# A change to a kernel

A Trainium2 kernel in raw Bass. Each change is traced through the code before it is run; then its result is given, and at the end why.

## The inputs

From the reference program:

~~~python
D_MODEL = 1024
BATCH = 1
SEQ = 512
DEPTH = 2
N_MIXERS = 2
HEAD_DIM = 64
ROPE_THETA = 10000.0
NORM_EPS = 1e-6
NSA_HEADS = 16
NSA_KV_HEADS = 4
CMP_LEN = 32
CMP_STRIDE = 16
CMP_HIDDEN = 256
SLC_LEN = 64
SLC_TOPK = 16
WIN_LEN = 512
FORCE_BONUS = 1e4
SLC_Q_CHUNK = 16
NSA_IN_DIM = NSA_HEADS * HEAD_DIM + 6 * NSA_KV_HEADS * HEAD_DIM + 3 * NSA_HEADS
SWA_HEADS = 16
SWA_KV_HEADS = 2
SWA_WINDOW = 128
SWA_IN_DIM = SWA_HEADS * HEAD_DIM + 2 * SWA_KV_HEADS * HEAD_DIM
Q_BLOCK = 128
D_FF = 2816
CONV_WIDTH = 3
N_A = (DEPTH + 1) // 2
N_B = DEPTH // 2
N_MIXERS_2 = 4
ROPE_THETA_2 = 500000.0
LN_EPS = 1e-5
RMS_EPS = 1e-6
MAX_POS_OFFSET = 4096
DIFF_HEADS = 8
DIFF_HEAD_DIM = 64
FOX_HEADS = 16
FOX_HEAD_DIM = 64
MLA_HEADS = 16
MLA_NOPE = 64
MLA_ROPE = 32
MLA_V = 64
MLA_Q_RANK = 384
MLA_KV_RANK = 256
MOBA_HEADS = 16
MOBA_HEAD_DIM = 64
MOBA_BLOCK = 256
MOBA_TOPK = 3
MOBA_Q_CHUNK = 32
PARTIAL_ROT = 64 // 4
DEEPNORM_ALPHA = (2 * DEPTH) ** 0.25
def setup_inputs(seed=0):
    out = dict(first_inputs(seed))
    for name, value in second_inputs(seed + 1).items():
        if name != "x":
            out[name + "_2"] = value
    return out
def setup_inputs(seed=0):
    import zlib
    import numpy as np
    out = dict(_drawn_inputs(seed))
    spreads = {}
    factors = {'nsa_cmp_pe': 5.905,
     'nsa_gate_b': 3.392,
     'swa_sinks': 2.851,
     'ffn_conv_b': 3.724,
     'norm_mix': 5.32,
     'norm_final': 2.709,
     'diff_lambda_q1_2': 200.0,
     'diff_lambda_q2_2': 8.0,
     'diff_lambda_k2_2': 8.0,
     'diff_subln_g_2': 117.378,
     'ffn_conv_b_2': 8.0,
     'swa_b_o': 8.0,
     'diff_lambda_k1_2': 8.0}
    for name, (base, spread) in spreads.items():
        noise = np.random.default_rng([zlib.crc32(name.encode()), seed]).standard_normal(out[name].shape)
        drawn = base * np.exp(spread * noise) if base else spread * noise
        out[name] = __import__('jax').numpy.asarray(drawn.astype(out[name].dtype))
    for name, factor in factors.items():
        out[name] = (out[name] * factor).astype(out[name].dtype)
    return out
~~~

## The kernel

This version passes the check below. Parts that the changes do not touch are left out, as marked.

~~~python
from contextlib import ExitStack
import numpy as np
import concourse.bass as bass
from concourse import mybir
F32 = mybir.dt.float32
F32R = mybir.dt.float32r
I32 = mybir.dt.int32
ALU = mybir.AluOpType
ACT = mybir.ActivationFunctionType
AX = mybir.AxisListType
P = 128
S = 512
D = 1024
KT = D // P
QT = S // P
# ... lines 16 to 18 left out
FT = FF // P
NCMP = 32
GROUPS = 4
CT = 8
# ... lines 23 to 31 left out
OUT_TILES, GU_TILES, DN_CHUNKS = 8, 2 * FT, FT * KT // CT
# ... lines 33 to 44 left out
NORMS = [("rms", MIX, None), ("rms", FFN, None), ("rms", MIX + 1, None), ("rms", FFN + 1, None),
# ... lines 46 to 49 left out
SC_HALF_PI, SC_BIAS, SC_SINK, SC_LAM, SC_GAIN, SC_EPS, SC_ONE = 0, 1, 9, 25, 32, 34, 36
CAUSAL = dict(
    k0=[0, 0, 0, 0], w=[128, 256, 384, 512], off=[0, 128, 384, 768],
# ... lines 53 to 55 left out
SLIDING = dict(
    k0=[0, 0, 128, 256], w=[128, 256, 256, 256], off=[0, 128, 384, 640],
# ... lines 58 to 71 left out
def chunk_at(kind, part, y=0):
# ... lines 73 to 80 left out
        before = next(z for z in range(8) if sum(CMP_AFTER[:z + 1]) > y)
# ... lines 82 to 88 left out
def proj_bank(x):
    return 6 + x % 2
def bank_at(kind, part, y=0):
    return proj_bank([x for x in ORDER[kind] if x[0] != "cmp"].index((part, y)))
# ... lines 93 to 98 left out
def before(name, kind):
    return sum(TOTALS[name][:LAYERS.index(kind)])
# ... lines 101 to 103 left out
    for kind in LAYERS:
# ... lines 105 to 127 left out
def four_layers(nc, x_in, stream, params, consts, positions, out, forget_rows):
    layers = plan()
    with ExitStack() as ctx:
        def sb(name, shape, dt=F32):
            return ctx.enter_context(nc.sbuf_tensor(name, shape, dt))
        def sem(name):
            return ctx.enter_context(nc.semaphore(name))
        X = sb("X", [P, KT * S])
# ... lines 136 to 142 left out
        WK = sb("WK", [P, 6, S])
# ... lines 144 to 148 left out
        ONE_F = sb("ONE_F", [P, P])
        PR = sb("PR", [P, PARAM_N])
        ST = sb("ST", [P, 5, QT])
        SD = sb("SD", [P, 2, 8 * QT])
        SC = sb("SC", [P, 38])
        GT = sb("GT", [P, 48 * QT])
        NM = sb("NM", [P, 2, 4])
        SM = sb("SM", [P, 2, 4])
# ... lines 157 to 180 left out
        FRH = at("FRH", o + 51200, S, F32R, 16)
        FRL = at("FRL", o + 56320, S, F32R, 16)
# ... lines 183 to 208 left out
        PS = ctx.enter_context(nc.psum_tensor("PS", [P, 8, S], F32))
# ... lines 210 to 217 left out
        chunk_split = sem("chunk_split")
        chunk_used = sem("chunk_used")
        x_updated = sem("x_updated")
        consts_ready = sem("consts_ready")
        angles_ready = sem("angles_ready")
        tables_ready = sem("tables_ready")
# ... lines 224 to 235 stand in the diff
        normed = sem("normed")
        h_hi = sem("h_hi")
# ... lines 238 to 252 left out
        mv_lo = sem("mv_lo")
        padded = sem("padded")
        m_scores = sem("m_scores")
        m_max = sem("m_max")
        m_probs = sem("m_probs")
# ... lines 258 to 267 left out
        out_lo = sem("out_lo")
        forget_read = sem("forget_read")
        forget_act = sem("forget_act")
        forget_dve = sem("forget_dve")
# ... lines 272 to 308 left out
        def tile(buf, t, off=0, n=S, p0=0, p1=P):
            if isinstance(t, int):
                return buf[p0:p1, t * S + off:t * S + off + n]
            return buf[p0:p1, bass.ds(t * S + off, n)]
# ... lines 313 to 316 left out
        class Steps:
            def __init__(self, eng, done):
                self.eng, self.done, self.base, self.k, self.i, self.per = eng, done, 0, 0, None, 0
            def sig(self, ins):
                ins.then_inc(self.done, 1)
                self.k += 1
            def wait(self):
                here = self.base + self.k
                self.eng.wait_ge(self.done, here if self.i is None else self.i * self.per + here)
            def link(self, ins):
                self.sig(ins)
                self.wait()
# ... lines 329 to 337 left out
        def _(sp):
# ... lines 339 to 371 left out
            for t in range(KT):
                sp.wait_ge(normed, 3 * KT + t + 1)
                sp.dma_start(out[:, t * S:(t + 1) * S], tile(X, t)).then_inc(out_landed, 16)
            sp.wait_ge(out_landed, 16 * KT)
        @block.gpsimd
        def _(pool):
            pool.wait_ge(ones_ready, 1)
            def split_one(c, i=0):
# ... lines 380 to 384 left out
                pool.tensor_scalar(hi[:, 32:], raw[:, w, 32:], 1.0, 1.0, ALU.mult, ALU.mult).then_inc(chunk_hi, 1)
                pool.wait_ge(chunk_hi, i * SLOTS + (c + 1))
                pool.tensor_tensor(WL[:, w], raw[:, w], hi.bitcast(F32), ALU.subtract
                                   ).then_inc(chunk_split, 1)
            def split(c, end):
                loops = (end - c) // SLOTS
                if loops > 1:
                    with pool.Fori(0, loops) as i:
                        for y in range(SLOTS):
                            split_one(c + y, i)
                    c += loops * SLOTS
                for c in range(c, end):
                    split_one(c)
# ... lines 398 to 402 left out
            def merged(n, q):
# ... lines 404 to 406 left out
                def scale(m, b):
# ... lines 408 to 413 left out
                def k_rest(u, c):
                    y = u % 2
                    pool.wait_ge(chunk_split, c)
                    pool.wait_ge(k_hi, before("k_hi", kind) + u + 1)
                    pool.tensor_tensor(MKL[0:HD, y, 0], RQ[0:HD, 1], MKH[0:HD, y, 0].bitcast(F32), ALU.subtract)
                    pool.tensor_tensor(MKL[HD:P, y, 1], RQ[HD:P, 1], MKH[HD:P, y, 1].bitcast(F32), ALU.subtract
                                       ).then_inc(k_lo, 1)
                    pool.wait_ge(k_lo, before("k_lo", kind) + u + 1)
                def out_rest(t):
                    pool.wait_ge(out_hi, before("out_hi", kind) + t + 1)
                    pool.tensor_tensor(tile(HL, t), O[:, t], tile(HH, t).bitcast(F32), ALU.subtract
                                       ).then_inc(out_lo, 1)
                split(q["proj_chunk"] + 3, c - 1)
                if kind == "diff":
                    k_rest(0, c - 1)
                split(c - 1, c)
# ... lines 430 to 443 stand in the diff
                        split(min(c + 1, last), min(c + 2, last))
                        if u < 7:
                            k_rest(u + 1, min(c + 2, last))
                    split(min(c + 2, last), min(c + 3, last))
                    c += 3
                if kind == "diff":
                    for t in range(1, 8, 2):
                        pool.wait_ge(post_hi, t + 1)
                        pool.tensor_tensor(tile(HL, t), WK[:, 4 + t % 2], tile(HH, t).bitcast(F32), ALU.subtract
# ... lines 453 to 455 left out
            def grouped(n, q):
# ... lines 457 to 459 left out
                def scale(m):
# ... lines 461 to 471 left out
                def out_rest(t):
                    pool.wait_ge(out_hi, before("out_hi", kind) + t + 1)
                    pool.tensor_tensor(tile(HL, t), O[:, t], tile(HH, t).bitcast(F32), ALU.subtract
                                       ).then_inc(out_lo, 1)
# ... lines 476 to 498 left out
            split(done, N_CHUNKS)
        @block.tensor
        def _(pe):
            def products(w, to, his, los, n_k=CT, start=True, stop=True, k0=0):
                for k in range(n_k):
                    h = WH[:, w, (k0 + k) * P:(k0 + k + 1) * P]
                    l = WL[:, w, (k0 + k) * P:(k0 + k + 1) * P]
                    pe.matmul(to, h, his[k], start=start and k == 0, stop=False)
# ... lines 507 to 518 stand in the diff
            def sums(to, squares):
                for b in range(QT):
                    last = pe.matmul(to(b), squares[:, b * P:(b + 1) * P], ONE_F[:, 0:1], start=True, stop=True)
                return last
# ... lines 523 to 526 left out
            def keep_busy(bank, n):
                for _ in range(n):
                    pe.matmul(PS[:, bank, 0:3 * P], IDR[:], MSK[:].rearrange("p a b -> p (a b)"), start=True, stop=True)
            def norm(k):
                ln = NORMS[k][0] == "ln"
# ... lines 532 to 552 stand in the diff
                ns, ng = len(steps), len(shape["groups"])
                def proj(part, y=0, k0=0, k1=CT):
                    c = c0 + chunk_at(kind, part, y)
                    if k0 == 0:
                        pe.wait_ge(chunk_split, c + 1)
                    last = products(c % SLOTS, PS[:, bank_at(kind, part, y)], h_his[k0:k1], h_los[k0:k1], k1 - k0,
                                    k0 == 0, k1 == CT, k0)
                    if k1 == CT:
                        last.then_inc(chunk_used, 1)
                def turn_v(i):
                    pe.wait_ge(mv_out, before("mv_out", kind) + i + 1)
                    if i >= 2:
                        pe.wait_ge(mv_lo, before("mv_lo", kind) + i - 1)
                    for b in range(QT):
                        last = pe.transpose(PS[:, 4 + i % 2, b * P:(b + 1) * P], WK[:, 4 + i % 2, b * P:(b + 1) * P], IDF[:])
                    last.then_inc(mv_turned, 1)
                def compress(j):
# ... lines 570 to 572 left out
                    pe.wait_ge(chunk_split, c + 1)
# ... lines 574 to 592 left out
                def scores(m):
# ... lines 594 to 597 left out
                    for s, places in enumerate(steps):
                        x = ns * m + s
                        if x >= 3:
                            pe.wait_ge(m_probs, before("m_probs", kind) + x - 2)
                        for t, a in places:
                            w, k0 = shape["w"][t], shape["k0"][t]
# ... lines 604 to 661 left out
                def fill(m):
                    u, i = divmod(m, per)
                    if not nsa:
# ... lines 665 to 668 left out
                        k0, k1 = {13: (0, 2), 14: (2, 4), 15: (4, 5), 16: (5, 6), 17: (6, 7)}.get(m, (0, 0))
# ... lines 670 to 688 left out
                    k0, k1 = {31: (0, 3), 32: (3, 5), 33: (5, 7)}.get(m, (0, 0))
# ... lines 690 to 756 left out
            def merged(n, q, k_norm):
                kind, c0 = q["kind"], q["proj_chunk"]
                fox = kind == "fox"
                def proj(x):
                    pe.wait_ge(chunk_split, c0 + x + 1)
                    products((c0 + x) % SLOTS, PS[:, proj_bank(x)], h_his, h_los).then_inc(chunk_used, 1)
                def turn_v(u):
                    x = 3 * u + (3 if fox else 2)
                    pe.wait_ge(mv_out, before("mv_out", kind) + u + 1)
                    for b in range(QT):
                        last = pe.transpose(PS[:, proj_bank(x), b * P:(b + 1) * P], WK[:, 4 + u % 2, b * P:(b + 1) * P],
                                            IDF[:])
                    last.then_inc(mv_turned, 1)
                def scores(m):
# ... lines 771 to 777 left out
                    for step, bank in enumerate(TILES_OF_BANK):
                        if m:
                            pe.wait_ge(m_probs, before("m_probs", kind) + 3 * (m - 1) + step + 1)
# ... lines 781 to 807 left out
                def values(m):
# ... lines 809 to 812 left out
                    if h == 0:
                        pe.wait_ge(mv_lo, before("mv_lo", kind) + u + 1)
                    waited = 0
                    for j, g, place, width in CAUSAL["blocks"]:
# ... lines 817 to 822 left out
                        if fox:
                            pe.matmul(to, MV[:, y, j, h], ph, start=j == 0, stop=False)
                            last = pe.matmul(to, MV[:, y, j, h], plo, start=False, stop=end)
                        else:
                            pe.matmul(to, MV[:, y, j, 0], ph, start=j == 0, stop=False)
                            pe.matmul(to, MV[:, y, j, 0], plo, start=False, stop=False)
# ... lines 829 to 841 stand in the diff
                            pe.wait_ge(k_lo, before("k_lo", kind) + u + 1)
# ... lines 843 to 848 stand in the diff
                        if more:
# ... lines 850 to 855 stand in the diff
                        turn(2 * u, (2,))
                        if more:
                            pe.wait_ge(q_lo, before("q_lo", kind) + u + 2)
                            proj(3 * u + 6)
# ... lines 860 to 873 stand in the diff
                for u in range(8):
                    more = u < 7
                    if more:
# ... lines 877 to 883 left out
                    if more:
                        pe.wait_ge(mv_lo, before("mv_lo", kind) + u + 1)
# ... lines 886 to 895 left out
                for t in range(8):
                    pe.wait_ge(post_sq, t + 1)
                    sums(lambda b: PS[:, 4, QT * t + b:QT * t + b + 1], WK[:, t % 2]).then_inc(post_sum, 1)
                keep_busy(7, 8)
                for t in range(8):
                    pe.wait_ge(post_diag, t + 1)
                    if t >= 2:
                        pe.wait_ge(post_out, t - 1)
# ... lines 904 to 915 stand in the diff
                c = q["gu_chunk"]
                def pair(f, i, j):
                    for y in range(2):
                        pe.wait_ge(chunk_split, i * 4 + (c + 2 * f + y + 1))
# ... lines 920 to 924 left out
                first_two(c, h_wait(2 * n + 1))
                if n:
                    pe.wait_ge(gated, n * FT)
                for y in range(2, 4):
                    pe.wait_ge(chunk_split, c + y + 1)
# ... lines 930 to 935 left out
                for half in range(2):
# ... lines 937 to 939 left out
                    def down_last(kk):
                        pe.wait_ge(chunk_split, c + kk + 1)
# ... lines 942 to 949 left out
                    def down(kk, i, start, stop):
                        pe.wait_ge(chunk_split, i * 4 + (c + kk + 1))
# ... lines 952 to 980 left out
        def _(act):
            own = Steps(act, act_step)
            def norm(k):
                kind, gain, bias = NORMS[k]
                act.preload_act_table(ACT.Sqrt)
                for t in range(KT):
                    if k == 0:
                        act.wait_ge(x_landed[t // 2], 16)
# ... lines 989 to 1002 stand in the diff
                        return
                    if kind == "ln":
                        act.wait_ge(normed, KT * (k - 5) + t + 1)
                    act.activation(tile(HH, t), normalised(k, t), ACT.Copy).then_inc(h_hi, 1)
                for t in range(KT):
                    act.wait_ge(scaled_x, KT * k + t + 1)
                    if kind == "ln":
                        act.activation(tile(X, t), WK[:, t % 4], ACT.Identity, scale=param("norms", gain * KT + t),
                                       bias=param("norms", bias * KT + t)).then_inc(normed, 1)
# ... lines 1012 to 1017 left out
            def grouped(n, q):
# ... lines 1019 to 1024 left out
                def evac_k(r, part, y):
# ... lines 1026 to 1030 left out
                    else:
                        act.activation(WK[:, r % 2], bank, ACT.Identity, bias=param("b_qkv", 8)).then_inc(k_out[kind], 1)
                def evac_q(u):
# ... lines 1034 to 1038 left out
                    if nsa:
                        act.activation(WK[:, 0], bank, ACT.Copy, scale=0.125).then_inc(q_out[kind], 1)
# ... lines 1041 to 1053 left out
                def evac_v(i, part, y):
# ... lines 1055 to 1059 left out
                    else:
                        act.activation(WK[:, 4], bank, ACT.Identity, bias=param("b_qkv", 9)).then_inc(mv_out, 1)
# ... lines 1062 to 1070 left out
                def cmp_first():
                    act.wait_ge(cmp_done, 1)
                    act.wait_ge(padded, before("padded", kind) + 1)
# ... lines 1074 to 1080 left out
                def exps(m, s):
                    act.wait_ge(m_max, before("m_max", kind) + ns * m + s + 1)
                    b = m % 2
                    for t, a in steps[s]:
                        w, o = shape["w"][t], shape["off"][t]
                        last = act.activation(GP[:, b, o:o + w], PS[:, (ns * m + s) % 3, a:a + w], ACT.Exp,
                                              bias=NM[:, b, t:t + 1], accum_out=SM[:, b, t:t + 1])
# ... lines 1088 to 1115 left out
                def out_first(t):
                    act.wait_ge(m_out, before("m_out", kind) + 2 * t + 2)
                    act.activation(tile(HH, t), O[:, t], ACT.Copy).then_inc(out_hi, 1)
# ... lines 1119 to 1194 left out
            def merged(n, q):
                kind, c0 = q["kind"], q["proj_chunk"]
                fox = kind == "fox"
# ... lines 1198 to 1204 left out
                def plain_q(u):
                    bank, y = tile_of(3 * u + 1), u % 2
                    act.activation(MQ[0:HD, y, 0], bank[0:HD], ACT.Copy, scale=0.125)
                    act.activation(MQ[HD:P, y, 1], bank[HD:P], ACT.Copy, scale=0.125)
                    act.activation(MQ1[0:HD, y, 0], bank[0:HD], ACT.Copy, scale=0.125)
                    act.activation(MQ1[HD:P, y, 1], bank[HD:P], ACT.Copy, scale=0.125).then_inc(q_hi, 1)
# ... lines 1211 to 1221 left out
                def evac_q(u):
# ... lines 1223 to 1225 left out
                    act.activation(WK[:, 0], bank, ACT.Copy, scale=0.125).then_inc(q_out[kind], 1)
# ... lines 1227 to 1241 left out
                def v_first(u):
                    y = u % 2
                    act.wait_ge(mv_turned, before("mv_turned", kind) + u + 1)
                    bank = PS[:, proj_bank(3 * u + (3 if fox else 2))]
                    if fox:
                        to, src = MV[:, y, :, :, 0:HD], bank.rearrange("p (t h d) -> p t h d", t=QT, h=2)
                    else:
                        to, src = MV[:, y, :, 0], bank.rearrange("p (t d) -> p t d", t=QT)
                    act.activation(to, src, ACT.Copy).then_inc(mv_hi, 1)
                def exps(m, b):
                    for step, bank in enumerate(TILES_OF_BANK):
# ... lines 1253 to 1257 left out
                        last.then_inc(m_probs, 1)
# ... lines 1259 to 1273 left out
                def out_first(t):
                    act.wait_ge(m_out, before("m_out", kind) + 2 * t + 2)
                    act.activation(tile(HH, t), O[:, t], ACT.Copy).then_inc(out_hi, 1)
                if fox:
                    bank = tile_of(0)
                    act.activation(WK[0:16, 0], bank[0:16], ACT.Identity, bias=param("b_f", 0, 1, 0, 16)
                                   ).then_inc(forget_read, 1)
                    plain_q(0)
                    act.wait_ge(forget_dve, 1)
                    own.link(act.activation(WK[0:16, 2], WK[0:16, 1], ACT.Exp, scale=-1.0))
                    act.activation(WK[0:16, 3], WK[0:16, 2], ACT.Ln, bias=1.0).then_inc(forget_act, 1)
                    plain_k(0)
                    act.wait_ge(forget_dve, 2)
                    act.dma_start(forget_rows[0], FRH[:].bitcast(F32)).then_inc(rows_landed, 16)
# ... lines 1288 to 1297 stand in the diff
                            turned_first(2 * u - 1, (2,))
                        exps(2 * u, 0)
                        if more:
                            plain_q(u + 1)
                            load_rows(u + 1)
# ... lines 1303 to 1309 stand in the diff
                        turned_first(2 * u, (2,))
                        if more:
# ... lines 1312 to 1324 stand in the diff
                    return
                act.preload_act_table(ACT.Exp)
# ... lines 1327 to 1329 left out
                act.activation(SC[:, SC_LAM + 2:SC_LAM + 4], SC[:, SC_LAM:SC_LAM + 2], ACT.Exp).then_inc(lam_act, 1)
# ... lines 1331 to 1333 left out
                v_first(0)
                for u in range(8):
                    more = u < 7
# ... lines 1337 to 1356 left out
            def feed_forward(n, q):
                c = q["gu_chunk"]
                act.preload_act_table(ACT.Silu)
                with act.Fori(0, FT // 2) as i:
                    for y in range(2):
# ... lines 1362 to 1364 left out
                        act.activation(WK[:, y], PS[:, 2 * y], ACT.Identity, scale=param("conv", cw + 2),
                                       bias=param("conv", cw + 3)).then_inc(conv_first, 1)
# ... lines 1367 to 1373 left out
            for n, q in enumerate(layers):
# ... lines 1375 to 1384 left out
                if q["kind"] == "diff":
                    act.preload_act_table(ACT.Sqrt)
                    act.wait_ge(m_out, before("m_out", "diff") + 8)
                    for t in range(8):
                        if t >= 2:
                            act.wait_ge(post_sum, t - 1)
                        act.activation(WK[:, t % 2], O[:, t], ACT.Square).then_inc(post_sq, 1)
# ... lines 1392 to 1405 left out
        def _(dve):
# ... lines 1407 to 1409 left out
            def split(src, hi, lo):
                own.link(dve.tensor_copy(hi, src))
                return dve.tensor_tensor(lo, src, hi.bitcast(F32), ALU.subtract)
            def diagonals(to, factors):
# ... lines 1414 to 1463 stand in the diff
                        if t >= 4:
                            dve.wait_ge(h_lo[t % 2], KT // 2 * k + (t - 4) // 2 + 1)
                        dve.scalar_tensor_tensor(out=normalised(k, t), in0=tile(X, t),
                                                 scalar=param("norms", gain * KT + t), in1=PS[:, 3],
                                                 op0=ALU.mult, op1=ALU.mult).then_inc(scaled_x, 1)
                        if t % 2:
                            lo(t - 1)
                if kind == "ln" and k < 8:
                    lo(KT - 2)
            def grouped(n, q):
# ... lines 1474 to 1477 left out
                def pad():
                    dve.memset(GKL[HD:P, 0].bitcast(F32), 0.0)
                    dve.memset(GKL[0:HD, 1].bitcast(F32), 0.0).then_inc(padded, 1)
                    dve.wait_ge(padded, before("padded", kind) + 1)
                def rope(src, to, out_of, done, k):
# ... lines 1483 to 1485 left out
                    own.wait()
                    own.link(dve.tensor_tensor(WK[:, 2], WK[:, 2], RS[:], ALU.mult))
                    dve.tensor_tensor(to, WK[:, 3], WK[:, 2], ALU.add).then_inc(done, 1)
# ... lines 1489 to 1507 left out
                def rest_v(i):
                    dve.wait_ge(mv_hi, before("mv_hi", kind) + i + 1)
                    b, v = divmod(i, 2)
                    dve.tensor_tensor(GV[:, b, :, 2 * v:2 * v + 2, HD:P],
                                      PS[:, 4 + i % 2].rearrange("p (t h d) -> p t h d", t=QT, h=2),
                                      GV[:, b, :, 2 * v:2 * v + 2, 0:HD].bitcast(F32), ALU.subtract).then_inc(mv_lo, 1)
# ... lines 1514 to 1678 left out
            def merged(n, q):
                kind = q["kind"]
                fox = kind == "fox"
                def pad():
                    dve.memset(MKL[HD:P, :, 0].bitcast(F32), 0.0)
                    last = dve.memset(MKL[0:HD, :, 1].bitcast(F32), 0.0)
                    if fox:
                        dve.memset(MQ1[HD:P, :, 0].bitcast(F32), 0.0)
                        own.link(dve.memset(MQ1[0:HD, :, 1].bitcast(F32), 0.0))
# ... lines 1688 to 1706 stand in the diff
                    dve.scalar_tensor_tensor(out=MQ[HD:P, y, 0], in0=bank[0:HD], scalar=0.125,
                                             in1=MQ[0:HD, y, 0].bitcast(F32), op0=ALU.mult, op1=ALU.subtract)
# ... lines 1709 to 1714 stand in the diff
                    dve.tensor_tensor(MKL[0:HD, y, 0], bank[0:HD], MKH[0:HD, y, 0].bitcast(F32), ALU.subtract)
                    dve.tensor_tensor(MKL[HD:P, y, 1], bank[HD:P], MKH[HD:P, y, 1].bitcast(F32), ALU.subtract
                                      ).then_inc(k_lo, 1)
                def rope(u, y, out_of, done):
                    dve.wait_ge(out_of, u + 1)
                    src = WK[:, y]
                    own.sig(dve.tensor_tensor(WK[:, 3], src, RC[:], ALU.mult))
                    own.sig(dve.stream_shuffle(WK[:, 2], src, swap8))
                    own.wait()
                    own.link(dve.tensor_tensor(WK[:, 2], WK[:, 2], RS[:], ALU.mult))
                    dve.tensor_tensor(RQ[:, y], WK[:, 3], WK[:, 2], ALU.add).then_inc(done, 1)
# ... lines 1726 to 1738 left out
                def v_rest(u):
# ... lines 1740 to 1747 left out
                    dve.tensor_tensor(to, src, hi.bitcast(F32), ALU.subtract).then_inc(mv_lo, 1)
# ... lines 1749 to 1755 left out
                def factor(m, b, done):
                    dve.wait_ge(m_probs, before("m_probs", kind) + 3 * m + 3)
                    dve.reciprocal(RR[:, b], SM[:, b]).then_inc(m_factor, done)
                def mix(u):
                    dve.wait_ge(m_probs, before("m_probs", kind) + 6 * u + 6)
# ... lines 1761 to 1765 left out
                    for t in range(QT):
                        a, w = CAUSAL["off"][t], CAUSAL["w"][t]
                        last = dve.scalar_tensor_tensor(out=PC[:, a:a + w], in0=MP[:, 1, a:a + w], scalar=RR[:, 1, t:t + 1],
                                                        in1=MP[:, 0, a:a + w], op0=ALU.mult, op1=ALU.add)
                    last.then_inc(m_mixed, 1)
                def turned_rest(m, gs):
                    for g in gs:
                        place, width = CAUSAL["groups"][g][1], TURN_WIDTH[g]
                        dve.wait_ge(m_hi, before("m_hi", kind) + 3 * m + g + 1)
                        dve.tensor_tensor(MTL[:, place:place + width], PS[:, TURN_BANK[g], 0:width],
                                          MTH[:, place:place + width].bitcast(F32), ALU.subtract).then_inc(m_lo, 1)
                def total(m):
# ... lines 1778 to 1788 stand in the diff
                        if u:
                            turned_rest(2 * u - 1, (2,))
                        maxima(2 * u, 0)
                        factor(2 * u, 0, 1)
                        if more:
                            plain_q(u + 1)
# ... lines 1795 to 1800 left out
                        if more:
# ... lines 1802 to 1804 left out
                        if more:
                            v_rest(u + 1)
# ... lines 1807 to 1812 stand in the diff
                rest_q(0)
                v_rest(0)
                for u in range(8):
                    more = u < 7
# ... lines 1817 to 1821 left out
                    if more:
# ... lines 1823 to 1832 left out
            def lambdas():
# ... lines 1834 to 1836 left out
                dve.tensor_reduce(SC[:, SC_LAM:SC_LAM + 2], prod, AX.X, ALU.add).then_inc(lam_dve, 1)
# ... lines 1838 to 1843 left out
            def sub_norm():
                dve.wait_ge(post_root, 1)
                own.link(dve.reciprocal(SD[:, 1], SD[:, 0]))
                for t in range(9):
                    if t < 8:
                        diagonals(WK[:, 2 + t % 2], SD[:, 1, QT * t:QT * t + QT]).then_inc(post_diag, 1)
# ... lines 1850 to 1855 left out
                    dve.scalar_tensor_tensor(out=WK[:, 4 + x % 2], in0=O[:, x], scalar=SC[:, SC_GAIN:SC_GAIN + 1],
                                             in1=PS[:, 5 + x % 2], op0=ALU.mult, op1=ALU.mult).then_inc(post_out, 1)
# ... lines 1858 to 1866 left out
            def out_project(n, q):
                c = q["out_chunk"]
                for t in range(OUT_TILES):
# ... lines 1870 to 1876 left out
                    last.then_inc(x_updated, 1)
# ... lines 1878 to 1993 left out
def tiles(w, n_k):
    k, m = w.shape
    pad = -m % P
# ... lines 1997 to 2006 left out
def place_heads(w, kind, width=HD):
# ... lines 2008 to 2016 left out
    for kind in LAYERS:
# ... lines 2018 to 2113 left out
~~~

## The check

Each version is built for the chip and then run in the instruction-level simulator with its race detector on. The run must end, and the outputs must be finite and agree with the reference within bounds. A version can fail by a data race, a semaphore race, a deadlock, NaN or inf, wrong values, a read of memory that it has not written, or a refusal by the build. The simulator fills memory that was never written with NaN and refuses most reads of bytes that still belong to an earlier tile.

## Change 1, to the kernel above

~~~diff
--- before.py
+++ after.py
@@ -224,12 +224,10 @@
         squared = sem("squared")
         added = sem("added")
         x_added = sem("x_added")
-        mean_diag = sem("mean_diag")
+        mean_sq = sem("mean_sq")
         variances = sem("variances")
         summed = sem("summed")
         rooted = sem("rooted")
-        diag_ready = sem("diag_ready")
-        scale_ready = sem("scale_ready")
         means_ready = sem("means_ready")
         centred = sem("centred")
         scaled_x = sem("scaled_x")
@@ -430,14 +428,17 @@
                 for u in range(8):
                     split(min(c, last), min(c + 1, last))
                     if kind == "fox":
+                        if u == 7:
+                            for t in range(3):
+                                out_rest(t)
                         scale(2 * u, 0)
                         split(min(c + 1, last), min(c + 2, last))
                         if u == 7:
-                            for t in range(3):
+                            for t in range(3, 6):
                                 out_rest(t)
                         scale(2 * u + 1, 1)
                         if u == 7:
-                            for t in range(3, 8):
+                            for t in range(6, 8):
                                 out_rest(t)
                     else:
                         scale(u, 0)
@@ -507,12 +508,12 @@
                     pe.matmul(to, h, los[k], start=False, stop=False)
                     last = pe.matmul(to, l, his[k], start=False, stop=stop and k == n_k - 1)
                 return last
-            def first_two(c, wait, banks=(0, 1), k0=0, k1=CT):
+            def first_two(c, wait, banks=(0, 1), k0=0, k1=CT, ys=(0, 1)):
                 if k0 == 0:
-                    pe.wait_ge(chunk_split, c + 2)
+                    pe.wait_ge(chunk_split, c + ys[-1] + 1)
                 for k in range(k0, k1):
                     wait(k)
-                    for y in range(2):
+                    for y in ys:
                         last = products((c + y) % SLOTS, PS[:, banks[y]], [h_his[k]], [h_los[k]], 1, k == 0, k == CT - 1, k)
                         if k == CT - 1:
                             last.then_inc(chunk_used, 1)
@@ -532,21 +533,20 @@
                 if k:
                     pe.wait_ge(x_updated, KT * (k - 1) + 4)
                     keep_busy(7, 12)
+                def spread(bank, x, start):
+                    return pe.matmul(PS[:, bank], ONE_F[:], x, start=start, stop=not start)
                 if ln:
-                    pe.wait_ge(x_added, (KT - 1) * (k - 4))
-                    sums(lambda b: PS[:, 4 + b, 1:2], WK[:, 5])
-                pe.wait_ge(added, (KT - 1) * (k + 1))
-                sums(lambda b: PS[:, 4 + b, 0:1], WK[:, 4]).then_inc(summed, 1)
-                if k:
-                    keep_busy(0, 6)
+                    pe.wait_ge(x_added, (KT - 2) * (k - 4))
+                    spread(4, WK[:, 5], True)
+                pe.wait_ge(added, (KT - 2) * (k + 1))
+                spread(5, WK[:, 4], True)
                 if ln:
-                    pe.wait_ge(mean_diag, k - 4)
-                    pe.matmul(PS[:, 2], ONE_F[:], WK[:, 0], start=True, stop=True).then_inc(means_ready, 1)
-                    keep_busy(0, 4)
-                pe.wait_ge(diag_ready, k + 1)
-                pe.matmul(PS[:, 3], ONE_F[:], WK[:, 5], start=True, stop=True).then_inc(scale_ready, 1)
+                    pe.wait_ge(x_updated, KT * k)
+                    spread(4, tile(X, KT - 1), False).then_inc(means_ready, 1)
+                pe.wait_ge(squared, KT * (k + 1))
+                spread(5, WK[:, 1], False).then_inc(summed, 1)
                 if 0 < k < 8:
-                    keep_busy(0, 18 if ln else 12)
+                    keep_busy(7, 22 if ln else 14)
             def grouped(n, q, k_norm):
                 kind, c0, nsa = q["kind"], q["proj_chunk"], q["kind"] == "nsa"
                 maps, steps, shape, per = MAPS[kind], SCORE_STEPS[kind], SHAPE[kind], PER_PAIR[kind]
@@ -829,13 +829,11 @@
                             last = pe.matmul(to, MV[:, y, j, 1], ph, start=False, stop=end)
                     last.then_inc(m_av, 1)
                 first_two(c0, h_wait(k_norm), (proj_bank(0), proj_bank(1)))
-                pe.wait_ge(padded, before("padded", kind) + 1)
                 if fox:
                     pe.wait_ge(forget_read, 1)
                     proj(2)
                     pe.wait_ge(q_lo, before("q_lo", kind) + 1)
                     proj(3)
-                    turn_v(0)
                     for u in range(8):
                         more = u < 7
                         if more:
@@ -843,6 +841,9 @@
                             proj(3 * u + 4)
                         if u:
                             turn(2 * u - 1, (2,))
+                        else:
+                            turn_v(0)
+                            pe.wait_ge(padded, before("padded", kind) + 1)
                         scores(2 * u)
                         if u:
                             values(2 * u - 1)
@@ -850,6 +851,7 @@
                             pe.wait_ge(mv_lo, before("mv_lo", kind) + u + 1)
                             proj(3 * u + 5)
                         else:
+                            pe.wait_ge(mv_lo, before("mv_lo", kind) + 8)
                             out_first(q, 0, 3)
                         turn(2 * u, (0, 1))
                         scores(2 * u + 1)
@@ -860,14 +862,20 @@
                         else:
                             out_first(q, 3, 6)
                         values(2 * u)
+                        if not more:
+                            pe.wait_ge(m_probs, before("m_probs", kind) + 48)
+                            out_first(q, 0, 2, (2,))
                         turn(2 * u + 1, (0, 1))
                         if more:
                             turn_v(u + 1)
-                    out_first(q, 6, 7)
+                    out_first(q, 2, 6, (2,))
                     turn(15, (2,))
+                    out_first(q, 6, 7, (0, 1, 2))
                     values(15)
-                    out_first(q, 7, 8)
+                    keep_busy(1, 12)
+                    out_first(q, 7, 8, (0, 1, 2))
                     return
+                pe.wait_ge(padded, before("padded", kind) + 1)
                 pe.wait_ge(k_out[kind], 1)
                 proj(2)
                 turn_v(0)
@@ -904,12 +912,15 @@
                     pe.matmul(PS[:, 5 + t % 2], ONE_F[:], WK[:, 2 + t % 2], start=True, stop=True
                               ).then_inc(post_scale, 1)
                 first_two(q["out_chunk"], lambda k: pe.wait_ge(post_lo[k % 2], k // 2 + 1))
-            def out_first(q, k0, k1):
-                first_two(q["out_chunk"], lambda k: pe.wait_ge(out_lo, before("out_lo", q["kind"]) + k + 1), (proj_bank(0), proj_bank(1)), k0, k1)
+            def out_first(q, k0, k1, ys=(0, 1)):
+                first_two(q["out_chunk"], lambda k: pe.wait_ge(out_lo, before("out_lo", q["kind"]) + k + 1),
+                          (proj_bank(0), proj_bank(1), 0), k0, k1, ys)
             def out_project(n, q):
                 c = q["out_chunk"]
-                for t in range(2, OUT_TILES):
-                    pe.wait_ge(x_updated, 2 * KT * n + t - 1)
+                three = q["kind"] in ("fox",)
+                for t in range(3 if three else 2, OUT_TILES):
+                    if t != 3 or not three:
+                        pe.wait_ge(x_updated, 2 * KT * n + t - 1)
                     pe.wait_ge(chunk_split, c + t + 1)
                     products((c + t) % SLOTS, PS[:, t % 2], h_his, h_los).then_inc(chunk_used, 1)
             def feed_forward(n, q):
@@ -989,14 +1000,16 @@
                     else:
                         act.wait_ge(x_updated, KT * (k - 1) + t + 1)
                     if t >= 2:
-                        act.wait_ge(added, (KT - 1) * k + max(t - 2, 1))
+                        act.wait_ge(added, (KT - 2) * k + max(t - 2, 1))
                     act.activation(WK[:, t % 2], tile(X, t), ACT.Square).then_inc(squared, 1)
                 if kind == "ln":
+                    act.wait_ge(means_ready, k - 4)
+                    act.activation(WK[:, 2], PS[:, 4], ACT.Square, scale=1.0 / D).then_inc(mean_sq, 1)
                     act.wait_ge(variances, k - 4)
-                    act.activation(ST[:, 0], ST[:, 3], ACT.Sqrt, bias=SC[:, SC_EPS + 1:SC_EPS + 2]).then_inc(rooted, 1)
+                    act.activation(PS[:, 2], WK[:, 3], ACT.Sqrt, bias=SC[:, SC_EPS + 1:SC_EPS + 2]).then_inc(rooted, 1)
                 else:
                     act.wait_ge(summed, k + 1)
-                    act.activation(ST[:, 0], PS[:, 4:8, 0], ACT.Sqrt, bias=SC[:, SC_EPS:SC_EPS + 1], scale=1.0 / D
+                    act.activation(PS[:, 2], PS[:, 5], ACT.Sqrt, bias=SC[:, SC_EPS:SC_EPS + 1], scale=1.0 / D
                                    ).then_inc(rooted, 1)
                 def hi(t):
                     if k == 8:
@@ -1288,10 +1301,10 @@
                     act.dma_start(forget_rows[1], FRL[:].bitcast(F32)).then_inc(rows_landed, 16)
                     evac_v(0)
                     act.preload_act_table(ACT.Exp)
-                    v_first(0)
                     act.wait_ge(padded, before("padded", kind) + 1)
                     act.wait_ge(rows_landed, 32)
                     load_rows(0)
+                    v_first(0)
                     for u in range(8):
                         more = u < 7
                         if u:
@@ -1303,7 +1316,7 @@
                         if u:
                             part(2 * u - 1)
                         if not more:
-                            for t in range(3):
+                            for t in range(3, 6):
                                 out_first(t)
                         turned_first(2 * u, (0, 1))
                         exps(2 * u + 1, 1)
@@ -1312,13 +1325,14 @@
                             plain_k(u + 1)
                             evac_v(u + 1)
                         else:
-                            for t in range(3, 6):
-                                out_first(t)
+                            out_first(6)
                         part(2 * u)
                         turned_first(2 * u + 1, (0, 1))
                         if more:
                             v_first(u + 1)
-                    out_first(6)
+                        if u == 6:
+                            for t in range(3):
+                                out_first(t)
                     turned_first(15, (2,))
                     part(15)
                     out_first(7)
@@ -1414,50 +1428,46 @@
                 return dve.tensor_tensor(to.rearrange("p (b c) -> p b c", b=QT), IDF[:].unsqueeze(1).to_broadcast([P, QT, P]),
                                          factors.unsqueeze(2).to_broadcast([P, QT, P]), ALU.mult)
             def accumulate(k, t):
-                if t == 0:
+                if t == 0 or t == KT - 1:
                     return
                 if NORMS[k][0] == "ln":
                     dve.wait_ge(x_updated, KT * (k - 1) + t + 1)
                     if t > 1:
-                        dve.wait_ge(x_added, (KT - 1) * (k - 5) + t - 1)
+                        dve.wait_ge(x_added, (KT - 2) * (k - 5) + t - 1)
                     dve.tensor_tensor(WK[:, 5], WK[:, 5] if t > 1 else tile(X, 0), tile(X, t), ALU.add
                                       ).then_inc(x_added, 1)
                 dve.wait_ge(squared, KT * k + t + 1)
                 if t > 1:
-                    dve.wait_ge(added, (KT - 1) * k + t - 1)
+                    dve.wait_ge(added, (KT - 2) * k + t - 1)
                 dve.tensor_tensor(WK[:, 4], WK[:, 4] if t > 1 else WK[:, 0], WK[:, t % 2], ALU.add
                                   ).then_inc(added, 1)
             def norm(k):
                 kind, gain, bias = NORMS[k]
+                def centre(t):
+                    dve.scalar_tensor_tensor(out=tile(X, t), in0=PS[:, 4], scalar=-1.0 / D, in1=tile(X, t),
+                                             op0=ALU.mult, op1=ALU.add).then_inc(centred, 1)
                 if kind == "ln":
+                    dve.wait_ge(mean_sq, k - 4)
+                    centre(0)
                     dve.wait_ge(summed, k + 1)
-                    own.link(dve.tensor_scalar(ST[:, 2], PS[:, 4:8, 1], 1.0 / D, None, ALU.mult))
-                    own.link(dve.tensor_tensor(ST[:, 4], ST[:, 2], ST[:, 2], ALU.mult))
-                    own.link(dve.scalar_tensor_tensor(out=ST[:, 3], in0=PS[:, 4:8, 0], scalar=1.0 / D, in1=ST[:, 4],
+                    own.link(dve.scalar_tensor_tensor(out=WK[:, 3], in0=PS[:, 5], scalar=1.0 / D, in1=WK[:, 2],
                                                       op0=ALU.mult, op1=ALU.subtract))
-                    dve.tensor_scalar(ST[:, 3], ST[:, 3], 0.0, None, ALU.max).then_inc(variances, 1)
-                    diagonals(WK[:, 0], ST[:, 2]).then_inc(mean_diag, 1)
-                    dve.wait_ge(means_ready, k - 4)
+                    dve.tensor_scalar(WK[:, 3], WK[:, 3], 0.0, None, ALU.max).then_inc(variances, 1)
+                    centre(1)
                 dve.wait_ge(rooted, k + 1)
-                own.link(dve.reciprocal(ST[:, 1], ST[:, 0]))
-                diagonals(WK[:, 5], ST[:, 1]).then_inc(diag_ready, 1)
-                def centre(t):
-                    dve.tensor_tensor(tile(X, t), tile(X, t), PS[:, 2], ALU.subtract).then_inc(centred, 1)
+                own.link(dve.reciprocal(PS[:, 3], PS[:, 2]))
                 def lo(t):
                     dve.wait_ge(h_hi, KT * k + t + 1)
                     dve.tensor_tensor(tile(HL, t), normalised(k, t), tile(HH, t).bitcast(F32), ALU.subtract
                                       ).then_inc(h_lo[0], 1)
-                if kind == "ln":
-                    centre(0)
-                dve.wait_ge(scale_ready, k + 1)
                 for t in range(KT):
                     if kind == "ln":
                         if t >= 4:
                             dve.wait_ge(normed, KT * (k - 5) + t - 3)
                         dve.wait_ge(centred, KT * (k - 5) + t + 1)
                         dve.tensor_tensor(WK[:, t % 4], tile(X, t), PS[:, 3], ALU.mult).then_inc(scaled_x, 1)
-                        if t < KT - 1:
-                            centre(t + 1)
+                        if t < KT - 2:
+                            centre(t + 2)
                         if t % 2 == 0 and t and k < 8:
                             lo(t - 2)
                     else:
@@ -1688,19 +1698,6 @@
                         dve.memset(MQ1[HD:HD + 2, :, 0].bitcast(F32), 1.0)
                         last = dve.memset(MQ1[0:2, :, 1].bitcast(F32), 1.0)
                     last.then_inc(padded, 1)
-                def forget():
-                    dve.wait_ge(forget_read, 1)
-                    z = WK[0:16, 0]
-                    dve.scalar_tensor_tensor(out=WK[0:16, 1], in0=z, scalar=-1.0, in1=z, op0=ALU.mult, op1=ALU.max
-                                             ).then_inc(forget_dve, 1)
-                    dve.wait_ge(forget_dve, 1)
-                    own.sig(dve.tensor_scalar(z, z, 0.0, None, ALU.min))
-                    dve.wait_ge(forget_act, 1)
-                    own.sig(dve.memset(WK[0:16, 1], 1.0))
-                    own.wait()
-                    own.link(dve.tensor_tensor(z, WK[0:16, 3], z, ALU.subtract))
-                    own.link(dve.tensor_tensor_scan(WK[0:16, 2], WK[0:16, 1], z, 0.0, ALU.mult, ALU.add))
-                    split(WK[0:16, 2], FRH[:], FRL[:]).then_inc(forget_dve, 1)
                 def plain_q(u):
                     bank, y = PS[:, proj_bank(3 * u + 1)], u % 2
                     dve.wait_ge(q_hi, before("q_hi", kind) + u + 1)
@@ -1709,6 +1706,20 @@
                     dve.scalar_tensor_tensor(out=MQ[0:HD, y, 1], in0=bank[HD:P], scalar=0.125,
                                              in1=MQ[HD:P, y, 1].bitcast(F32), op0=ALU.mult, op1=ALU.subtract
                                              ).then_inc(q_lo, 1)
+                def forget():
+                    dve.wait_ge(forget_read, 1)
+                    z = WK[0:16, 0]
+                    dve.scalar_tensor_tensor(out=WK[0:16, 1], in0=z, scalar=-1.0, in1=z, op0=ALU.mult, op1=ALU.max
+                                             ).then_inc(forget_dve, 1)
+                    dve.wait_ge(forget_dve, 1)
+                    own.sig(dve.tensor_scalar(z, z, 0.0, None, ALU.min))
+                    plain_q(0)
+                    dve.wait_ge(forget_act, 1)
+                    own.sig(dve.memset(WK[0:16, 1], 1.0))
+                    own.wait()
+                    own.link(dve.tensor_tensor(z, WK[0:16, 3], z, ALU.subtract))
+                    own.link(dve.tensor_tensor_scan(WK[0:16, 2], WK[0:16, 1], z, 0.0, ALU.mult, ALU.add))
+                    split(WK[0:16, 2], FRH[:], FRL[:]).then_inc(forget_dve, 1)
                 def plain_k(u):
                     bank, y = PS[:, proj_bank(3 * u + 2)], u % 2
                     dve.wait_ge(k_hi, before("k_hi", kind) + u + 1)
@@ -1778,11 +1789,10 @@
                     a, z = HD * (m % 2), HD * (m % 2) + HD
                     dve.wait_ge(m_part, before("m_part", kind) + m + 1)
                     dve.tensor_tensor(O[a:z, m // 2], PS[a:z, AV_BANK], WK[a:z, 2], ALU.add).then_inc(m_out, 1)
-                pad()
                 if fox:
                     forget()
-                    plain_q(0)
                     plain_k(0)
+                    pad()
                     v_rest(0)
                     for u in range(8):
                         more = u < 7
@@ -1807,6 +1817,7 @@
                     turned_rest(15, (2,))
                     total(15)
                     return
+                pad()
                 lambdas()
                 rope_k(0)
                 rope_q(0)
~~~

### Trace

1. Hunks in order.
- Semaphores: `mean_diag`, `diag_ready`, `scale_ready` go; `mean_sq` comes.
- Pool `merged`: `out_rest` splits at u=7 as 0..2, 3..5, 6..7, the first before `scale(14, 0)`.
- `first_two` gains `ys`.
- PE `norm`: `spread` matmuls into banks 4 and 5; `keep_busy` moves to bank 7.
- PE fox: `padded` and `turn_v(0)` move; a `mv_lo` wait is added; output chunk 2 goes to bank 0 early; `keep_busy(1, 12)`.
- `out_first` and `out_project` handle three chunks.
- ACT `norm`: counts of KT-2; WK[2], PSUM bank 2.
- ACT fox: `v_first(0)` after `load_rows(0)`; `out_first` earlier.
- DVE `norm`: centre, variance and reciprocal over whole tiles, bank 3.
- DVE fox: `plain_q(0)` inside `forget`; `pad` after `plain_k(0)`.

2. Counts of `added`. `accumulate` now returns at t=0 and t=7, so t=1..6 give 6 = KT-2. ACT waits `max(t - 2, 1)`. At t=2 it needs 1, whose add read WK[0] and WK[1]. At t=4 it needs 2, the add that read the t=2 square. At t=7 it needs 5, the add that read the t=5 square in WK[1]. The t=7 square stays in WK[1] for PE, which waits `squared, KT * (k + 1)`. `x_added` likewise totals 6 per ln norm, with first k=5: PE waits 6*(5-4)=6. These counts agree.

3. Sums. Bank 4 receives ones times WK[5] (tiles 0..6) with start, then X tile 7 without start, so it holds the full column sum on all partitions. Bank 5 receives WK[4] and then WK[1]. Each group is in its own bank, so no start clears the other's bits. The mean square is `(PS4/D)^2` in WK[2], and the variance is PS5/D minus it. The arithmetic matches the old one.

4. Is bank 4 or 5 still being read when the first spread starts? That spread waits for six adds, so tiles 0..6 are updated. After `out_project` tile 7 is in bank 7 % 2 = 1. After the down projection its bank is in omitted lines; the printed `keep_busy(7, 12)` already runs at four updates. That rules out bank 7 only. Nothing printed places tile 7 in bank 4 or 5.

5. Norm hazards. ACT squares PS4, then raises `mean_sq`; `centre(0)` waits for it, so the two do not meet in bank 4. It also follows `means_ready`, raised by the matmul that read X tile 7. `centre(1)` reads bank 4 while ACT writes bank 2, a different bank. The reciprocal reads bank 2 after `rooted` and writes bank 3. The Trainium skill's page on PSUM allows VectorE and ScalarE fp32 writes there; each new VectorE instruction has at most one PSUM tensor input. WK[1] is rewritten only after `summed`. `centre(t + 2)` for t=0..5 covers tiles 2..7, and `centred` totals 8. The last h waits of the following projections come after the last reads of banks 3 and 4.

6. Fox start. ACT raises `forget_read`, runs `plain_q(0)`, then waits `forget_dve` 1. DVE raises that, then takes `plain_q(0)` with `q_hi` already coming. PE gets `q_lo` for `proj(3)` and places v in bank 7. `plain_k(0)` on ACT precedes its `padded` wait, so DVE reaches `pad`. `pad` writes partition halves opposite to those of plain_q and plain_k, and ACT loads rows only after `padded`. PE waits `padded` before `scores(0)`. `turn_v(0)` uses bank 7 and `proj(4)` bank 6, released by the `k_lo` wait. `v_first(0)` waits for that turn; `v_rest(0)` and the first maxima follow. No cycle appears.

7. HH overwritten too early? `out_first(0..2)` on ACT runs at the end of u=6, after `v_first(7)`, which waits for `turn_v(7)`. PE issues that after proj(24), the last use of the projection input, and it needs the evacuated v. `m_out` 6 comes from head 5, long finished. The pool writes HL after `out_hi`. This closes.

8. Banks 6 and 7 at u=7. v of u=7 is x=24, bank 6, read by `v_rest(7)`. The added `mv_lo` + 8 waits for it, and DVE has passed `plain_k(7)` by then, which covers bank 7.

9. Bank 0. `m_probs` + 48 is 3*16, every exp, so score banks 0..2 are free. The ranges for chunk 2 are k=0..1, 2..5, 6, 7: each once, start at 0 and stop at 7. Chunk 3 goes to bank 1 without a wait; its last foreign reader was an exp. t=4 waits for three updates, so tile 2 has left bank 0. `keep_busy(1, 12)` and chunk 3 are both on PE. The turn and AV bank numbers are omitted.

10. Can the chunk 2 wait deadlock? PE waits for `chunk_split` out+3 before `turn(15)`. The pool's third split at u=7 follows `out_rest(7)`, which needs head 15. So chunk out+2 must be split by the second one, after `scale(14, 0)`. Fox has 25 projection chunks. If c starts at proj+5, u=7 begins at c=proj+26, and the second split covers proj+27 = out+2. If c starts at proj+4, it stops at out+1 and the kernel hangs. The starts of c and `last` are omitted. The line `split(q["proj_chunk"] + 3, c - 1)` does work only if c is at least proj+5 for some kind, and fox has the extra leading chunk. The printed lines lean towards no hang.

11. Pool order otherwise. `out_rest(0..2)` needs only ACT work from u=6. `out_rest(3..5)` needs `m_out` up to 12. PE needs `out_lo` 3 before `turn(14)`, and those come before `scale(14, 0)`. `out_rest(6)` needs `m_out` 14, from head 13. These hold.

12. Forecast: no printed line gives a fault. The riskiest access is the early third output chunk: bank 0 is closed by `m_probs` + 48, and its split by the likely starting c. The remaining doubt is a deadlock there; a pass is expected.

Verdict before the run: it passes the check (chance of passing: 71 in 100).

### Result

The version passed the check. It also gave the right result on a Trainium2 chip.

## Why change 1 passed

A near version failed with a data race:

~~~text
PsumBankConflict: PSUM bank conflict (core 0): Activation READ(PS) and the earlier DVE READ(PS) both use PSUM bank 4, partitions 0-31, and nothing orders them: the earlier instruction is DVE instruction #1383 and engine Activation is only synchronized with DVE instructions through #1382.
[cut]
~~~

From that version to this one:

~~~diff
--- before.py
+++ after.py
@@ -1448,7 +1448,6 @@
                                              op0=ALU.mult, op1=ALU.add).then_inc(centred, 1)
                 if kind == "ln":
-                    dve.wait_ge(means_ready, k - 4)
+                    dve.wait_ge(mean_sq, k - 4)
                     centre(0)
-                    dve.wait_ge(mean_sq, k - 4)
                     dve.wait_ge(summed, k + 1)
                     own.link(dve.scalar_tensor_tensor(out=WK[:, 3], in0=PS[:, 5], scalar=1.0 / D, in1=WK[:, 2],
~~~

The tightest place is PSUM bank 4 in the ln norm. PE leaves the column sum there, and two engines then read it: ACT in `act.activation(WK[:, 2], PS[:, 4], ACT.Square, scale=1.0 / D)` and DVE in `centre(0)`, whose `in0=PS[:, 4]`. The Trainium skill's PSUM page says two different engines may not access one bank and quadrant at once, reads against reads included.

The line that keeps them apart is `dve.wait_ge(mean_sq, k - 4)`, placed before `centre(0)`: `mean_sq` is raised by ACT's own read, so DVE starts after it. ACT's next instruction writes `PS[:, 2]`, so `centre(1)` meets nobody in bank 4.

The near version waited there only for `means_ready`, raised by PE. That wait released both engines at once, and `mean_sq` was awaited only after `centre(0)`. The message reports exactly this: Activation READ and DVE READ of bank 4 with nothing ordering them. The message gives only the id of the DVE instruction, but `centre(0)` is the only bank 4 read that the differing lines newly put behind `mean_sq`, and the race is gone with them. Dropping the `means_ready` wait loses nothing, since ACT waits for `means_ready` before the square that raises `mean_sq`.

The trace in hindsight. The forecast was right. Step 5 decided it: it names ACT's square of bank 4, `mean_sq`, and `centre(0)` behind it, which is the pair that collided in the near version. Step 10 rested on the unprinted start of `c` and on `last`; the pass settles that no hang follows. Steps 4 and 9 left the last tile's bank after the down projection and the turn and AV banks open; the race-free run settles those for the simulator, and the chip gave right values. Step 12 ranked bank 0 above bank 4 as the riskiest.

To carry over. When a norm's statistics move into a PSUM bank and quadrant that both ScalarE and VectorE read, check that one engine's read is ordered after the other's, as here by a wait on a semaphore raised by the other's read, because a shared wait on the matmul that filled the bank leaves the two reads unordered.
